# A change to a kernel

A Trainium2 kernel in Tile. Each change is traced through the code before it is run; then its result is given, and at the end why.

## The inputs

From the reference program:

~~~python
D_MODEL = 1024
BATCH = 1
SEQ = 256
DEPTH = 2
CTX_LEN = 256
GRID_W = 64
HEAD_DIM = 64
BRANCH_W = D_MODEL // 2
ATT_HEADS = BRANCH_W // HEAD_DIM
ATT_KV_HEADS = 2
ATT_GROUP = ATT_HEADS // ATT_KV_HEADS
WINDOW = 128
BLOCK = 128
ROPE_BASE = 10000.0
NEG_INF = -1e30
RWKV_HEADS = BRANCH_W // HEAD_DIM
RWKV_W = RWKV_HEADS * HEAD_DIM
W_LORA = 64
A_LORA = 64
G_LORA = 128
DECAY_SCALE = 0.606531
GN_EPS = 64e-5
S5_W = BRANCH_W
S5_GROUP_CH = 16
S5_GROUPS = S5_W // S5_GROUP_CH
S5_STATE = 64
D_FF = 2816
FFN_RES = 0.5
N_BRANCH = 3
N_MOD = 9
ALPHA = (2.0 * DEPTH) ** 0.25
BETA = (8.0 * DEPTH) ** -0.25
LN_EPS = 1e-6
ATT_Q = ATT_HEADS * HEAD_DIM
ATT_KV = ATT_KV_HEADS * HEAD_DIM
ATT_IN = ATT_Q + 2 * ATT_KV
RWKV_IN = 3 * RWKV_W + 2 * W_LORA + A_LORA + G_LORA
N_IN = ATT_IN + RWKV_IN + S5_W + N_BRANCH * D_MODEL
F32 = jnp.float32
kernel_name = 'hybrid_dit_gqa_rwkv7_s5_block'
~~~

The reference program's inputs, by name, type and shape:

~~~text
x: float32 [1, 256, 1024]
c: float32 [1, 1024]
ctx: float32 [1, 256, 1024]
c_ctx: float32 [1024]
w_ada: float32 [2, 1024, 9216]
b_ada: float32 [2, 9216]
ln_g: float32 [2, 3, 1024]
ln_b: float32 [2, 3, 1024]
ffn_w_in: float32 [2, 2, 1024, 5632]
ffn_w_out: float32 [2, 2, 2816, 1024]
w_in: float32 [2, 1024, 6208]
attn_sink: float32 [2, 8]
rwkv_mu: float32 [2, 1856]
rwkv_w0: float32 [2, 2, 512]
rwkv_w2: float32 [2, 2, 64, 512]
rwkv_a0: float32 [2, 512]
rwkv_a2: float32 [2, 64, 512]
rwkv_g2: float32 [2, 128, 512]
rwkv_k_k: float32 [2, 512]
rwkv_k_a: float32 [2, 512]
rwkv_r_k: float32 [2, 8, 64]
rwkv_gn_g: float32 [2, 512]
rwkv_gn_b: float32 [2, 512]
s5_a_re: float32 [2, 2, 32, 64]
s5_a_im: float32 [2, 2, 32, 64]
s5_log_step: float32 [2, 2, 32]
s5_b_re: float32 [2, 32, 64, 16]
s5_b_im: float32 [2, 32, 64, 16]
s5_c_re: float32 [2, 32, 16, 64]
s5_c_im: float32 [2, 32, 16, 64]
s5_d: float32 [2, 512]
s5_glu_w: float32 [2, 512, 512]
s5_glu_b: float32 [2, 512]
branch_proj: float32 [2, 3, 512, 1024]
w_out: float32 [2, 1024, 1024]
~~~

## The kernel

This version passes the check below. Parts that the changes do not touch are left out, as marked.

~~~python
import math
from contextlib import ExitStack, nullcontext
import numpy as np
import concourse.bass as bass
import concourse.tile as tile
from concourse import mybir
from concourse._compat import with_exitstack
F32 = mybir.dt.float32
F32R = mybir.dt.float32r
AF = mybir.ActivationFunctionType
ALU = mybir.AluOpType
PSUM = bass.MemoryType.PSUM
DRAM = bass.MemoryType.DRAM
D = 1024
SEQ = 256
DEPTH = 2
DFF = 2816
NF = DFF // 128
ALPHA = (2.0 * DEPTH) ** 0.25
FFN_RES = 0.5
LN_EPS = 1e-6
P = 128
HIGH = 300
WB, NWA = (3, 3, 3), 5
TAIL, NFIRST, AHEAD = 14, 5, 600
EARLY = ("AR", "BK", "bo", "v", "tm", "glo")
class Ctx:
    def __init__(self, ctx, tc):
        self.tc, self.nc = tc, tc.nc
        nc = self.nc
        self.cp = ctx.enter_context(tc.tile_pool(name="consts", bufs=1))
        self.wp = self.pool(ctx, "w")
        self.up = ctx.enter_context(tc.tile_pool(name="u", bufs=16))
        self.tp = ctx.enter_context(tc.tile_pool(name="tiny", bufs=2))
        self.dp = ctx.enter_context(tc.tile_pool(name="dram", bufs=1, space=DRAM))
        self.uid = 0
        self.mm = None
    def pool(self, es, name, bufs=1):
        return es.enter_context(self.tc.tile_pool(name=name, bufs=bufs, reuse_waits="tile"))
    def pools(self, es, name, slots, wbufs=None):
        self.sp = self.pool(es, f"s_{name}", slots)
        self.more_weights(es, name, wbufs)
    def more_weights(self, es, name, bufs):
        self.wps, self.wi = [(self.wp, WB)], 0
        if bufs:
            self.wps.append((self.pool(es, f"w_{name}"), bufs))
    def psum(self, es, name, nacc, nwide=0):
        self.ps = es.enter_context(self.tc.tile_pool(name=f"ps_{name}", bufs=3, space=PSUM, reuse_waits="tile"))
        self.nacc, self.nwide, self.ntmp = nacc, nwide, 8 - nacc - 2 * nwide
    def wide(self):
        return self.ps.tile([P, 2, 512], F32, name=self.n("pw"), tag="pw", bufs=self.nwide)
    def q(self, tag, bufs):
        return self.qp.tile([P, 512], F32, name=self.n(tag), tag=tag, bufs=bufs)
    def s(self, tag, bufs, dtype=F32):
        pool = self.ep if tag in EARLY else self.sp
        return pool.tile([P, 512], dtype, name=self.n(tag), tag=tag, bufs=bufs)
    def late(self, base, tag="late", bufs=12):
        return self.sp.tile([P, 512], F32, name=self.n(base), tag=tag, bufs=bufs)
    def load_x(self, src, after=None):
        nc, xt = self.nc, []
        for i in range(4):
            xt.append([self.late("x") for _ in range(2)])
            if src[i] is not None:
                for h in range(2):
                    nc.sync.dma_start(xt[i][h], src[i][:, h * 512:h * 512 + 512])
        return xt
    def uslot(self, dtype=F32R, base="u"):
        return self.up.tile([P, 512], dtype, name=self.n(base), tag="u")
    def n(self, base):
        self.uid += 1
        return f"{base}_{self.uid}"
    def slot(self, dtype=F32, base="s"):
        return self.sp.tile([P, 512], dtype, name=self.n(base), tag="s")
    def big(self, n, base):
        return self.sp.tile([P, n], F32, name=self.n(base), tag=base, bufs=1)
    def acc(self):
        return self.ps.tile([P, 512], F32, name=self.n("acc"), tag="acc", bufs=self.nacc)
    def tmp(self):
        return self.ps.tile([P, 512], F32, name=self.n("pt"), tag="pt", bufs=self.ntmp)
    def split_w(self, src, ahead=0):
        with self.tc.high_priority(offset=ahead) if ahead else nullcontext():
            return self.split(src, ahead and self.wi % 2)
    def split(self, src, aside):
        nc = self.nc
        pool, bufs = self.wps[self.wi % len(self.wps)]
        self.wi += 1
        raw, hi, lo = (pool.tile([P, 512], dt, name=self.n(tag), tag=tag, bufs=b)
                       for tag, dt, b in zip(("wr", "wh", "wl"), (F32, F32R, F32R), bufs))
        nc.sync.dma_start(raw.rearrange("p (k n) -> p k n", k=src.shape[1]), src)
        nc.scalar.copy(hi, raw)
        (nc.gpsimd if aside else nc.vector).tensor_tensor(lo, raw, hi.bitcast(F32), ALU.subtract)
        return hi, lo
    def columns(self, w, c, n=P, ahead=0):
        v = w.rearrange("(k p) n -> p k n", p=P)
        out, step = [], 512 // n
        for k0 in range(0, v.shape[1], step):
            hi, lo = self.split_w(v[:, k0:k0 + step, c:c + n], ahead)
            out += [(hi[:, i * n:i * n + n], lo[:, i * n:i * n + n]) for i in range(step)]
        return out
    def mm3(self, ps, wh, wl, xh, xl, first, last):
        nc = self.nc
        with self.tc.issue_after(self.mm) if first and self.mm is not None else nullcontext():
            nc.tensor.matmul(ps, wh, xh, start=first, stop=False)
        nc.tensor.matmul(ps, wh, xl, start=False, stop=False)
        i = nc.tensor.matmul(ps, wl, xh, start=False, stop=last)
        if last:
            self.mm = getattr(i, "ins", i)
    def sum(self, ps, ws, xs):
        for i, (w, x) in enumerate(zip(ws, xs)):
            self.mm3(ps, *w, *x, i == 0, i == len(ws) - 1)
    def rsqrt(self, out, var, eps):
        nc = self.nc
        shape = list(out.shape)
        t = self.tp.tile(shape, F32, name=self.n("rs"), tag="rs")
        e = self.tp.tile(shape, F32, name=self.n("re"), tag="re")
        nc.vector.tensor_scalar(t, var, eps, None, ALU.add)
        nc.gpsimd.memset(e, -0.5)
        nc.gpsimd.tensor_tensor(out, t, e, ALU.pow)
def ada(k, w_ada_l, b_ada_l, cond, groups, dst, rows_dram):
    nc = k.nc
    for chunks in groups:
        ps = k.tmp()
        n = len(chunks)
        m = 32 * n
        bt = k.sp.tile([P, 512], F32, name=k.n("mb"), tag="mb", bufs=1)
        for ci, ch in enumerate(chunks):
            nc.sync.dma_start(bt[32 * ci:32 * ci + 32, :],
                              b_ada_l[ch * 512:(ch + 1) * 512].rearrange("(o n) -> o n", o=1).broadcast_to([32, 512]))
        for kk in range(8):
            for ci, ch in enumerate(chunks):
                w = k.sp.tile([P, 512], F32, name=k.n("wa"), tag="wa", bufs=NWA)
# ... lines 132 to 136 left out
        nc.vector.tensor_tensor(rows[:m], ps[:m], bt[:m], ALU.add)
        for ci, ch in enumerate(chunks):
            nc.sync.dma_start(rows_dram[:, ch * 512:(ch + 1) * 512], rows[32 * ci:32 * ci + 2, :])
        pt = k.tmp()
        for i in range(4):
            nc.tensor.transpose(pt[:, i * P:i * P + m], rows[:m, i * P:(i + 1) * P], k.ident[:m, :m])
        for ci, ch in enumerate(chunks):
            nc.vector.tensor_copy(dst[:, :, ch * 4:ch * 4 + 4].rearrange("p s i -> p i s"),
                                  pt.rearrange("p (i c) -> p i c", i=4)[:, :, 32 * ci:32 * ci + 2])
        yield
def ln_stats(k, halves):
    nc = k.nc
    st = k.tp.tile([P, 2, 6], F32, name=k.n("bs"), tag="bs", bufs=4)
    for i, h in enumerate(halves):
        nc.vector.bn_stats(st[:, i, :], h)
    return ln_aggr(k, st)
def ln_aggr(k, st):
    nc = k.nc
    ag = k.tp.tile([P, 2], F32, name=k.n("ag"), tag="ag", bufs=4)
    nc.vector.bn_aggr(ag, st)
    r = k.tp.tile([P, 1], F32, name=k.n("rstd"), tag="rstd", bufs=4)
    k.rsqrt(r, ag[:, 1:2], LN_EPS)
    return ag, r
class Modulate:
    def __init__(self, k, mods, shift, scale):
        self.k, self.mods, self.shift = k, mods, shift
        self.u = [k.uslot() for _ in range(8)], [k.uslot() for _ in range(8)]
        self.sc1 = k.tp.tile([P, 2, 8], F32, name=k.n("sc1"), tag="sc1")
        k.nc.vector.tensor_scalar(self.sc1, mods[:, :, scale * 8:scale * 8 + 8], 1.0, None, ALU.add)
    def stream(self, s, xt):
        k, nc = self.k, self.k.nc
        nrm = []
        for t in xt:
            ag, r = ln_stats(k, t)
            nb = k.tp.tile([P, 1], F32, name=k.n("nb"), tag="nb", bufs=4)
            nc.vector.scalar_tensor_tensor(nb, ag[:, 0:1], -1.0, r, ALU.mult, ALU.mult)
            nt = [k.slot(base="nrm") for _ in range(2)]
            for h in range(2):
                nc.scalar.activation(nt[h], t[h], AF.Identity, bias=nb, scale=r)
            nrm.append(nt)
        return lambda: self.features(s, nrm)
    def features(self, s, nrm):
        k, nc = self.k, self.k.nc
        sl = slice(s * 256, s * 256 + 256)
        for f in range(8):
            pt = k.tmp()
            for j in range(2):
                nc.tensor.transpose(pt[:, j * P:(j + 1) * P], nrm[j][f // 4][:, (f % 4) * P:(f % 4 + 1) * P], k.ident)
            hi, lo = self.u[0][f][:, sl], self.u[1][f][:, sl]
            sc, sh = self.sc1[:, s, f:f + 1], self.mods[:, s, self.shift * 8 + f:self.shift * 8 + f + 1]
            v = k.sp.tile([P, 256], F32, name=k.n("v"), tag="v", bufs=2)
            nc.scalar.activation(hi, pt[:, :256], AF.Identity, bias=sh, scale=sc)
            if f % 2:
                nc.scalar.activation(v, pt[:, :256], AF.Identity, bias=sh, scale=sc)
            else:
                nc.vector.tensor_scalar(v, pt[:, :256], sc, sh, ALU.mult, ALU.add)
            nc.gpsimd.tensor_tensor(lo, v, hi.bitcast(F32), ALU.subtract)
def bcast_rows(k, src_row, base, halves=(0, 1)):
    out = []
    for h in halves:
        t = k.late(base, *(("gate", 2) if base == "gate" else ()))
        k.nc.scalar.dma_start(t, src_row[h * 512:(h + 1) * 512].rearrange("(o n) -> o n", o=1).broadcast_to([P, 512]))
        out.append(t)
    return out
class Residual:
    def __init__(self, k, xt, gates, g_row, b_row, res):
        self.k, self.xt, self.res = k, xt, res
        self.gates = {(s, h): bcast_rows(k, gates[s], "gate", (h,))[0] for h in range(2) for s in range(len(gates))}
        self.g = bcast_rows(k, g_row, "g_bc")
        self.b = bcast_rows(k, b_row, "b_bc")
        self.st = {}
    def half(self, i, h, ps):
        k, nc = self.k, self.k.nc
        t = k.slot(base="rt")
        nc.vector.scalar_tensor_tensor(t, ps, self.res, self.gates[i // 2, h], ALU.mult, ALU.mult)
        x = self.xt[i][h]
        nc.vector.scalar_tensor_tensor(x, x, ALPHA, t, ALU.mult, ALU.add)
        if i not in self.st:
            self.st[i] = k.tp.tile([P, 2, 6], F32, name=k.n("rbs"), tag="rbs", bufs=6)
        nc.vector.bn_stats(self.st[i][:, h, :], x)
    def finish(self, i):
        k, nc = self.k, self.k.nc
        ag, r = ln_aggr(k, self.st[i])
        for h in range(2):
            x = self.xt[i][h]
            nc.vector.scalar_tensor_tensor(x, x, ag[:, 0:1], self.g[h], ALU.subtract, ALU.mult)
            nc.vector.scalar_tensor_tensor(x, x, r, self.b[h], ALU.mult, ALU.add)
def first_sums(k, w, cols, u, nstream, then):
    k.more_weights(None, None, None)
    sums = [k.acc() for _ in cols]
    for c, ps in zip(cols, sums):
        k.sum(ps[:, :256], k.columns(w, c, ahead=AHEAD), [(h[:, :256], l[:, :256]) for h, l in zip(*u)])
    if then:
        with k.tc.issue_after(k.mm):
            then()
    return sums
def other_sums(k, w, cols, u, sums):
    for c, ps in zip(cols, sums):
        k.sum(ps[:, 256:], k.columns(w, c), [(h[:, 256:], l[:, 256:]) for h, l in zip(*u)])
        yield ps
FFN_COLS = [part * DFF + f * P for f in range(NF) for part in range(2)]
def ffn(k, first, side, before, mods, mrows, base, w1, w2, g_row, b_row, u, close, nstream=2):
    nc = k.nc
    ntok = 256 * nstream
    hh, hl, sums = [], [], {}
    def elementwise(f):
        g, v = (sums.pop(2 * f + part) for part in range(2))
        sg = k.slot(base="sg")
        nc.scalar.activation(sg[:, :ntok], g[:, :ntok], AF.Silu)
        nc.vector.tensor_tensor(sg[:, :ntok], sg[:, :ntok], v[:, :ntok], ALU.mult)
        h_hi, h_lo = k.slot(F32R, "hh"), k.slot(F32R, "hl")
        nc.scalar.copy(h_hi[:, :ntok], sg[:, :ntok])
        nc.gpsimd.tensor_tensor(h_lo[:, :ntok], sg[:, :ntok], h_hi.bitcast(F32)[:, :ntok], ALU.subtract)
        hh.append(h_hi)
        hl.append(h_lo)
        side(f)
    ready = other_sums(k, w1, FFN_COLS, u, first) if nstream > 1 else iter(first)
    for i, c in enumerate(FFN_COLS):
        sums[i] = next(ready) if i < len(first) else drain(gemm_T(k, u, w1, c, ntok))
        if i % 2:
            elementwise(i // 2)
    xt = before()
    gates = [mrows[s, (base + 2) * D:(base + 3) * D] for s in range(nstream)]
    r = Residual(k, xt, gates, g_row, b_row, FFN_RES)
    return down(k, r, hh, hl, w2, nstream, close)
def down(k, r, hh, hl, w, nstream, close):
    nc = k.nc
    wv = w.rearrange("(f p) n -> p f n", p=P)
    nf, nt = len(hh), 2 * nstream
    accs, count = {}, {}
    def load(h, f, ahead=0):
        return k.split_w(wv[:, f:f + 1, h * 512:h * 512 + 512], ahead)
    def products(ws, h, f, tiles):
        for i in tiles:
            n = count[i, h] = count.get((i, h), 0) + 1
            if n == 1:
                accs[i, h] = k.acc()
            tk, ps = slice(i * P, (i + 1) * P), accs[i, h]
            nc.tensor.matmul(ps, hh[f][:, tk], ws[0], start=n == 1, stop=False)
            nc.tensor.matmul(ps, hh[f][:, tk], ws[1], start=False, stop=False)
            nc.tensor.matmul(ps, hl[f][:, tk], ws[0], start=False, stop=n == nf)
        for i in tiles:
            if count[i, h] == nf:
                r.half(i, h, accs[i, h])
    todo = [(h, f) for h in range(2) for f in range(nf)]
    ntail = min(TAIL, 2 * nf) if nstream > 1 else 0
    for t in todo[:2 * nf - ntail]:
        products(load(*t), *t, range(nt))
    tail, kept = todo[2 * nf - ntail:], {}
    for s in range(nstream):
        if s:
            n = len(k.wps) * min(b[1] for _, b in k.wps)
            tail = tail[-n:] + [t for h in (1, 0) for t in tail[:-n] if t[0] == h]
            kept = {t: kept[t] for t in tail[:n]}
        for t in tail:
            if t not in kept:
                kept[t] = load(*t, AHEAD)
            products(kept[t], *t, (2 * s, 2 * s + 1))
        for i in (2 * s, 2 * s + 1):
            r.finish(i)
        then = close(s, r.xt[2 * s:2 * s + 2])
        if then and s < nstream - 1:
            then()
    return then
ATT_IN = 768
DECAY = 0.606531
GN_EPS = 64e-5
C = 64
NCH = 8
PF = dict(mu=0, w0=15, a0=23, kk=27, ka=31, rk=35, gg=39, gb=43, d=47, gl=51)
NPF = 55
def load_pf(k, l, a):
    nc = k.nc
    rows = k.tp.tile([NPF, P], F32, name=k.n("pfr"), tag="pfr", bufs=1)
    v = lambda ap: ap.rearrange("(r p) -> r p", p=P)
    mu = a["rwkv_mu"][l]
    q = [(0, 13, v(mu[0:1664])), (13, 1, v(mu[1664:1792])), (14, 1, v(mu[1728:1856])),
         (15, 8, a["rwkv_w0"][l].rearrange("d (r p) -> (d r) p", p=P)),
         (23, 4, v(a["rwkv_a0"][l])), (27, 4, v(a["rwkv_k_k"][l])), (31, 4, v(a["rwkv_k_a"][l])),
         (35, 4, a["rwkv_r_k"][l].rearrange("(r h) p -> r (h p)", h=2)),
         (39, 4, v(a["rwkv_gn_g"][l])), (43, 4, v(a["rwkv_gn_b"][l])), (47, 4, v(a["s5_d"][l])), (51, 4, v(a["s5_glu_b"][l]))]
    for r, n, ap in q:
        nc.scalar.dma_start(rows[r:r + n, :], ap)
    pt = k.tmp()
    nc.tensor.transpose(pt[:, :NPF], rows, k.ident[:NPF, :NPF])
    pf = k.tp.tile([P, NPF + 19], F32, name=k.n("pf"), tag="pf", bufs=2)
# ... lines 323 to 327 left out
def drain(g):
    while True:
        try:
            next(g)
        except StopIteration as e:
            return e.value
def gemm_T(k, u, w, c, tok=512):
    nc = k.nc
    uh, ul = u
    ws = k.columns(w, c)
    ps = k.acc()
    for kk in range(8):
        k.mm3(ps[:, :tok], *ws[kk], uh[kk][:, :tok], ul[kk][:, :tok], kk == 0, kk == 7)
        if kk % 2 and kk < 7:
            yield tok / 400
    return ps
def shift_mix(k, ps, pf, row, ns=2, tag=None):
    nc = k.nc
    zm = k.qp.tile([P, 2, 258], F32, name=k.n("zm"), tag="zm", bufs=1)
    nc.gpsimd.memset(zm[:, :, 0:1], 0.0)
    nc.gpsimd.memset(zm[:, :, 257:258], 0.0)
    p2 = ps.rearrange("p (s t) -> p s t", s=2)[:, :ns]
    nc.scalar.activation(zm[:, :ns, 1:257], p2, AF.Copy, scale=pf[:, NPF + row:NPF + row + 1])
    o = (k.s if tag[0] in ("v", "glo") else k.q)(*tag)
    o2 = o.rearrange("p (s t) -> p s t", s=2)[:, :ns]
    nc.vector.scalar_tensor_tensor(o2, p2, pf[:, row:row + 1], zm[:, :ns, 0:256], ALU.mult, ALU.add)
    nc.gpsimd.tensor_tensor(o2, o2, zm[:, :ns, 2:258], ALU.add)
    return o
class Rwkv:
    def __init__(self, k, l, a, u, w_in, pf, ctx_out):
        self.k, self.l, self.a, self.u, self.w, self.pf, self.ctx_out = k, l, a, u, w_in, pf, ctx_out
        self.ns = 1 + ctx_out
        self.tok = 256 * self.ns
        self.yd = k.dp.tile([512, 512], F32, name=k.n("rwy"), tag=f"rwy{l}")
    def common(self):
        k, nc, u, pf, tok = self.k, self.k.nc, self.u, self.pf, self.tok
        ps = yield from gemm_T(k, u, self.w, ATT_IN + 1536)
        self.wlo = shift_mix(k, ps, pf, 12, tag=("lo", 2))
        nc.scalar.activation(self.wlo, self.wlo, AF.Tanh)
        ps = yield from gemm_T(k, u, self.w, ATT_IN + 1664)
        self.alo = shift_mix(k, ps, pf, 13, tag=("lo", 2))
        ps = yield from gemm_T(k, u, self.w, ATT_IN + 1728, tok)
        self.glo = shift_mix(k, ps, pf, 14, self.ns, tag=("glo", 1))
        nc.scalar.activation(self.glo[:, :tok], self.glo[:, :tok], AF.Sigmoid)
    def col(self, name, i):
        c = PF[name] + i
        return self.pf[:, c:c + 1]
    def prep(self, p, res):
        k, nc, pf, tok, ns = self.k, self.k.nc, self.pf, self.tok, self.ns
        cs = slice(p * P, (p + 1) * P)
        lw = k.qp.tile([P, 2, P], F32, name=k.n("lw"), tag="lw", bufs=2)
# ... lines 379 to 383 left out
        zr = yield from gemm_T(k, self.u, self.w, ATT_IN + p * P, tok)
        r = shift_mix(k, zr, pf, p, ns, tag=("z", 2))
        yield
        zv = yield from gemm_T(k, self.u, self.w, ATT_IN + 1024 + p * P)
# ... lines 388 to 413 left out
        AR, BK = [], []
        pc = k.tp.tile([P, 2, NCH], F32, name=k.n("pc"), tag="pc", bufs=2)
        ch = lambda ap: ap.rearrange("p (n c) -> p n c", c=C)
        for d in range(2):
# ... lines 418 to 433 left out
            for st in range(2):
# ... lines 435 to 440 left out
                A, B = k.s("AR", 8), k.s("BK", 4)
# ... lines 442 to 451 left out
                ar[st], bk[st] = A, B
            AR.append(ar)
            BK.append(bk)
            yield
        res.update(AR=AR, BK=BK, pc=pc, v=v, bonus=bonus, p=p)
    def front(self, pr):
        k, nc = self.k, self.k.nc
        AR, BK = pr["AR"], pr["BK"]
        G = [[k.sp.tile([P, 8, 128], F32, name=k.n("G"), tag="G", bufs=8) for _ in range(2)] for _ in range(2)]
# ... lines 461 to 474 left out
        sysd = k.dp.tile([2, 16, 64, 64], F32, name=k.n("sysd"), tag="sysd", bufs=2)
# ... lines 476 to 478 left out
        A = k.sp.tile([P, 16, 16], F32, name=k.n("sysA"), tag="sysA", bufs=1)
# ... lines 480 to 483 left out
        T = k.sp.tile([P, 2, 16, 16], F32, name=k.n("sysT"), tag="sysT", bufs=1)
        prd = k.sp.tile([P, 225], F32, name=k.n("sysP"), tag="sysP", bufs=1)
# ... lines 486 to 499 left out
        X0 = k.sp.tile([P, 2, 16, C], F32, name=k.n("X0"), tag="X0", bufs=1)
# ... lines 501 to 503 left out
        for _ in range(4):
            yield 2
    def back(self, pr):
        k, nc = self.k, self.k.nc
        BK, Gv, X0 = pr["BK"], pr["G"], pr["X0"]
        BT, Z = [], []
        for st in range(2):
            for n2 in range(2):
                z = k.s("Z", 4)
                for d in range(2):
# ... lines 514 to 536 left out
                    yield 1
                Z.append(z)
            bt = []
            for h in range(2):
# ... lines 541 to 546 left out
                nc.scalar.copy(t, pb)
                bt.append(t)
                yield 1
            BT.append(bt)
        mb = lambda m: m[:, None, :].broadcast_to([P, 8, C])
        u8 = lambda ap: ap.rearrange("p (u c) -> p u c", c=C)
        X2T = [None, None]
        def mm(lhs, rhs):
            ps = k.tmp()
            for j in range(8):
                for h in range(2):
                    rows = slice(64 * h, 64 * h + 64)
                    nc.tensor.matmul(ps[rows, j * C:(j + 1) * C], lhs(j, h, rows), rhs[rows, j * C:(j + 1) * C],
                                     start=True, stop=True)
            return ps
        def double(st):
            LT = lambda j, h, rows: Gv(8 * st + j, 1 - h)[rows, 0:64]
# ... lines 564 to 586 left out
    def chain(self, pr):
        k, nc = self.k, self.k.nc
        AR, G = pr["AR"], pr["G"]
        o = pr["o"] = k.s("o", 1)
        S = None
        for st in range(2):
            out = st == 1 or self.ctx_out
            for n in range(4):
                Z = pr["Z"][2 * st + n // 2].rearrange("p (n d h c) -> p n d h c", n=2, d=2, h=2)[:, n % 2]
                BT = lambda d, h: pr["BT"][st][h][:, (2 * n + d) * C:(2 * n + d) * C + C]
                u0 = 8 * st + 2 * n
                py = k.tmp()
                for d in range(2):
                    for h in range(2):
                        rows, opp = slice(64 * h, 64 * h + 64), slice(64 - 64 * h, 128 - 64 * h)
                        o_ = py[opp, d * C:(d + 1) * C]
                        if S is not None:
                            nc.tensor.matmul(o_, AR[d][st][rows, n * 128:n * 128 + C], S[rows, d * C:(d + 1) * C],
                                             start=True, stop=False)
                        nc.tensor.matmul(o_, G(u0 + d, h)[rows, 0:64], Z[rows, d, h], start=S is None, stop=True)
                yield 1.5
                Y = k.sp.tile([P, 128], F32, name=k.n("Y"), tag="Y", bufs=2)
# ... lines 609 to 616 left out
                for h in range(2):
                    rows = slice(64 * h, 64 * h + 64)
                    src = pu[rows, :128].rearrange("p (d c) -> p d c", d=2)
                    if h:
                        nc.vector.tensor_scalar(Z[rows, :, 1 - h], src, -1.0, None, ALU.mult)
                    else:
                        nc.scalar.mul(Z[rows, :, 1 - h], src, -1.0)
                yield 1.5
                last = st == 1 and n == 3
                Sn = None
                if not last:
# ... lines 628 to 632 left out
                    Sn = k.sp.tile([P, 128], F32, name=k.n("S"), tag="S", bufs=2)
                    add = pst[:, :128]
                    if S is not None:
                        nc.vector.tensor_tensor(Sn, S, add, ALU.add)
                        add = Sn
# ... lines 638 to 659 left out
                S = Sn
                yield 1.5
    def finish(self, pr):
        k, nc, p, n = self.k, self.k.nc, pr["p"], self.tok
        o = pr["o"]
        pm = k.tmp()
        nc.tensor.matmul(pm[:, :n], k.ones_bd, o[:, :n], start=True, stop=True)
        dv = k.s("tm", 2)
        nc.vector.scalar_tensor_tensor(dv[:, :n], pm[:, :n], -1.0 / 64, o[:, :n], ALU.mult, ALU.add)
        nc.scalar.activation(o[:, :n], dv[:, :n], AF.Square)
        pv = k.tmp()
        nc.tensor.matmul(pv[:, :n], k.ones_bd, o[:, :n], start=True, stop=True)
        nc.scalar.activation(o[:, :n], pv[:, :n], AF.Sqrt, bias=k.epsgn, scale=1.0 / 64)
        nc.vector.reciprocal(o[:, :n], o[:, :n])
        nc.vector.tensor_tensor(dv[:, :n], dv[:, :n], o[:, :n], ALU.mult)
        nc.vector.tensor_scalar(dv[:, :n], dv[:, :n], self.col("gg", p), self.col("gb", p), ALU.mult, ALU.add)
        nc.gpsimd.tensor_tensor(dv[:, :n], dv[:, :n], pr["bonus"][:, :n], ALU.add)
        lg = k.sp.tile([P, P], F32, name=k.n("lg"), tag="lg", bufs=1)
        nc.sync.dma_start(lg, self.a["rwkv_g2"][self.l][:, p * P:(p + 1) * P])
        pg = k.tmp()
        nc.tensor.matmul(pg[:, :n], lg, self.glo[:, :n], start=True, stop=True)
        nc.vector.tensor_tensor(dv[:, :n], dv[:, :n], pg[:, :n], ALU.mult)
        nc.sync.dma_start(self.yd[p * P:(p + 1) * P, :n], dv[:, :n])
    def first(self):
        pr = self.pr = [{} for _ in range(4)]
        yield from self.common()
        yield from self.prep(0, pr[0])
        yield from self.front(pr[0])
        for p in range(2):
            yield from both(self.back(pr[p]), self.prep(p + 1, pr[p + 1]))
            yield from both(self.chain(pr[p]), self.front(pr[p + 1]))
            self.finish(pr[p])
            yield
        yield from both(self.back(pr[2]), self.prep(3, pr[3]))
    def last(self):
        pr = self.pr
        yield from both(self.chain(pr[2]), self.front(pr[3]))
        self.finish(pr[2])
        yield from self.back(pr[3])
        yield from self.chain(pr[3])
        self.finish(pr[3])
        yield
def both(a, b):
    for c in a:
        next(b, None)
        yield c
    yield from b
def split_slot(k, v, n=512):
    nc = k.nc
    hi, lo = k.uslot(), k.uslot()
    nc.scalar.copy(hi[:, :n], v[:, :n])
    nc.gpsimd.tensor_tensor(lo[:, :n], v[:, :n], hi.bitcast(F32)[:, :n], ALU.subtract)
    return hi, lo
def rwkv_consts():
    s = np.arange(128)[:, None] % 64
    t = np.arange(64)[None, :]
    gm = np.concatenate([(s < t), (s <= t)], 1)
    m16 = (s // 32 == t // 32) & (s // 16 % 2 == 1) & (t // 16 % 2 == 0)
    m32 = (s >= 32) & (t < 32)
    ob = (np.arange(128)[:, None] // 64 == np.arange(128)[None, :] // 64)
    anti = s + t == 63
    sm = np.broadcast_to((np.arange(512) % 64 != 0)[None, :], (128, 512))
    return [("ident", np.eye(128)), ("gmask", gm), ("m16", m16), ("m32", m32), ("ones_bd", ob), ("anti", anti), ("scanmask", sm)]
def setup_consts(k, arr, table):
    nc = k.nc
    n = arr.shape[1]
    t = k.cp.tile([P, n], F32, name="cst", tag="cst")
# ... lines 727 to 731 left out
    k.eps12 = k.cp.tile([P, 1], F32, name="eps12", tag="eps12")
    nc.vector.memset(k.eps12, 1e-12)
    k.sysr = [k.dp.tile([2, 64, 32, 64], F32, name=f"sysr{i}", tag=f"sysr{i}") for i in range(2)]
    k.epsgn = k.cp.tile([P, 1], F32, name="epsgn", tag="epsgn")
    nc.vector.memset(k.epsgn, GN_EPS)
L5 = 8
TWO_PI_A = 6.28125
TWO_PI_B = 0.0019350051879882812
TWO_PI_C = 3.019916050561733e-07
RND = 12582912.0
def cmul(nc, e, orr, oi, ar, ai, br, bi, t):
    e.tensor_tensor(orr, ar, br, ALU.mult)
    e.tensor_tensor(t, ai, bi, ALU.mult)
    e.tensor_tensor(orr, orr, t, ALU.subtract)
    e.tensor_tensor(oi, ar, bi, ALU.mult)
    e.tensor_tensor(t, ai, br, ALU.mult)
    e.tensor_tensor(oi, oi, t, ALU.add)
SIN_C = (-0.16666666663883212, 0.008333332769329755, -0.00019841086683807944, 2.75364713121978e-06, -2.4080340105632404e-08)
COS_C = (-0.49999999963991615, 0.04166665936941333, -0.0013888651845764064, 2.4774592409462825e-05, -2.6297764843283154e-07)
EXP_C = (0.5000000013514746, 0.16666666719306192, 0.04166646426204711, 0.008333298345011732, 0.0013933726919490616, 0.0001989938983899484)
def horner(V, out, z, cs):
    V.tensor_scalar(out, z, cs[-1], None, ALU.mult)
    for c in cs[-2::-1]:
        V.scalar_tensor_tensor(out, out, c, z, ALU.add, ALU.mult)
def precise_exp(k, out, x, t1, t2, t3):
    V = k.nc.vector
# ... lines 758 to 769 left out
def s5_tables(k, l, a, res):
    nc = k.nc
    tab = k.dp.tile([P, 32, 5, 128], F32, name=k.n("s5tab"), tag=f"s5tab{l}")
    slot = k.late
# ... lines 774 to 776 left out
    are, aim, mag, th, t1, t2, lr, li = (n6[:64, i] for i in range(8))
# ... lines 778 to 780 left out
    dt = k.tp.tile([64, 1], F32, name=k.n("dt"), tag="dt")
# ... lines 782 to 784 left out
    V, G = nc.vector, nc.gpsimd
    s1 = [k.tp.tile([64, 1], F32, name=k.n("dts"), tag=f"dts{i}") for i in range(3)]
# ... lines 787 to 832 left out
    lo = 1
# ... lines 834 to 844 left out
    for x, src in enumerate((pr, pi)):
# ... lines 846 to 855 left out
    for x, src in ((Br, "s5_b_re"), (Bi, "s5_b_im")):
# ... lines 857 to 860 left out
    CT = []
    for src in ("s5_c_re", "s5_c_im"):
# ... lines 863 to 872 left out
    ed = k.dp.tile([32, 16, 240], F32, name=k.n("s5ed"), tag="s5ed")
    def twice(x, g):
        lhs = k.tp.tile([P, 2, 16], F32, name=k.n("s5l"), tag="l", bufs=6)
        G.tensor_copy(lhs, v3(x)[:, g:g + 1].broadcast_to([P, 2, 16]))
        return lhs.rearrange("p x c -> p (x c)")
# ... lines 878 to 900 left out
        ws = halves(wt)
# ... lines 902 to 909 left out
    def convolution(g0, wo):
        nci = k.tp.tile([P, 2, 16], F32, name=k.n("nci"), tag="l", bufs=6)
# ... lines 912 to 926 left out
        for gi in range(2):
            nc.scalar.dma_start(ed[g0 + gi], e[32 * gi:32 * gi + 16, :240])
    def transposed(g0, ws):
        pt = k.tmp()
        for i in range(4):
            nc.tensor.transpose(pt[:, i * 128:i * 128 + 128], ws[:, i * 128:i * 128 + 128], k.ident)
        nc.scalar.copy(ws, pt)
        for x in range(2):
            nc.sync.dma_start(tab[:, g0:g0 + 2, 1 + x, :], ws[:, x * 256:x * 256 + 256].rearrange("p (g c) -> p g c", g=2))
    done = None
    for g0 in range(0, 34, 2):
# ... lines 938 to 948 left out
class S5:
    def __init__(self, k, l):
        self.k, self.l = k, l
        self.ud = k.dp.tile([8, 512, 64], F32, name=k.n("s5u"), tag="s5u", bufs=1)
        self.yd = k.dp.tile([8, 512, 64], F32, name=k.n("s5y"), tag="s5y", bufs=1)
    def put_u(self, q, ps):
        k, nc = self.k, self.k.nc
        s = k.q("st", 2)
        nc.scalar.copy(s.rearrange("p (t j) -> p t j", t=8), ps.rearrange("p (j t) -> p t j", t=8))
        nc.sync.dma_start(self.ud[:, q * 128:q * 128 + 128, :].rearrange("t p j -> p t j"), s.rearrange("p (t j) -> p t j", t=8))
    def drive(self, tab):
        k, nc = self.k, self.k.nc
        U = k.big(2048, "s5U")
# ... lines 962 to 967 left out
        for blk in range(4):
            gs = slice(blk * 8, blk * 8 + 8)
            ps = k.wide()
            for x in range(2):
                w = k.qp.tile([P, 1024], F32, name=k.n("s5w"), tag="s5w", bufs=3)
# ... lines 973 to 982 left out
    def states(self):
        k, V, x4 = self.k, self.k.nc.vector, self.x4
        l8 = k.l8[self.l]
        for i in range(1, 64):
            t = k.sp.tile([P, 2, 2, 32], F32, name=k.n("s5st"), tag="s5st", bufs=2)
# ... lines 988 to 994 left out
        for blk in range(4):
            n4 = k.sp.tile([P, 1024], F32, name=k.n("s5N"), tag="s5N", bufs=4).rearrange("p (x g j) -> p x g j", x=2, j=64)
# ... lines 997 to 1001 left out
            k.nc.gpsimd.memset(n4[b, :, :, 63:64], 0.0)
            self.n4.append(n4)
        yield
    def read(self, tab):
        k, nc = self.k, self.k.nc
        Y = self.X[:, :2048]
        for blk in range(4):
# ... lines 1009 to 1011 left out
            for gi in range(8):
                if gi == 0:
                    w = []
                    for i in (0, 3, 4):
                        w.append(k.sp.tile([P, 1024], F32, name=k.n("s5r"), tag="s5r", bufs=4))
                        nc.sync.dma_start(w[-1].rearrange("p (g c) -> p g c", g=8), tab[:, blk * 8:blk * 8 + 8, i, :])
                o = ps[:, gi * 64:gi * 64 + 64]
                ws = [t[:, gi * 128:gi * 128 + 128] for t in w]
                nc.tensor.matmul(o, ws[0], self.u3[:, blk * 8 + gi], start=True, stop=False)
                nc.tensor.matmul(o, ws[1], self.n4[blk][:, 0, gi], start=False, stop=False)
                nc.tensor.matmul(o, ws[2], self.n4[blk][:, 1, gi], start=False, stop=True)
            nc.scalar.copy(Y[:, blk * 512:blk * 512 + 512], ps)
            yield 5
# ... lines 1025 to 1029 left out
    def gelu(self, pf):
        k, nc = self.k, self.k.nc
        ge = []
        for q in range(4):
# ... lines 1034 to 1041 left out
            nc.scalar.activation(g.rearrange("p (j t) -> p t j", t=8), t3(yq), AF.Gelu_apprx_tanh)
            ge.append(g)
        return ge
    def glu(self, a, pf, ge, n):
        k, nc, l = self.k, self.k.nc, self.l
        gw = []
        for q in range(4):
            t = k.q("gw", 4)
            nc.sync.dma_start(t, a["s5_glu_w"][l][q * P:(q + 1) * P])
            gw.append(t)
        for q in range(4):
            ps = k.acc()
# ... lines 1054 to 1059 left out
NEG = -8e30
def att_consts():
    d = np.arange(128)
    R = np.zeros((128, 128), np.float32)
# ... lines 1064 to 1078 left out
class Attention:
    def __init__(self, k, l, a, zd, acst, ctx_out):
        self.k, self.l, self.a, self.zd, self.acst, self.ctx_out = k, l, a, zd, acst, ctx_out
        self.yd = k.dp.tile([512, 512], F32, name=k.n("atty"), tag=f"atty{l}")
    def load(self, i, n=512):
        t = self.k.q("attz", 4)
        self.k.nc.sync.dma_start(t[:, :n], self.zd[i * P:(i + 1) * P, :n])
        return t
    def rope(self, t):
        k, nc, cst = self.k, self.k.nc, self.cst
        q = t[:, :256]
        pr = k.wide()[:, 0, :256]
        nc.tensor.matmul(pr, cst["rot"], q, start=True, stop=True)
        s = k.q("rope", 2)
        nc.vector.tensor_tensor(s[:, :256], pr, cst["sin"], ALU.mult)
        nc.gpsimd.tensor_tensor(q, q, cst["cos"], ALU.mult)
        nc.gpsimd.tensor_tensor(q, q, s[:, :256], ALU.add)
    def run(self):
# ... lines 1097 to 1099 left out
        for c, t in ((0, ct[0]), (512, ct[1])):
            w = min(512, self.acst[0].shape[1] - c)
            nc.scalar.dma_start(t[:, :w], self.acst[0][:, c:c + w])
        off = 0
        for name, w in self.acst[1]:
            cst[name] = ct[off // 512][:, off % 512:off % 512 + w]
            off += w
        key, vz = self.load(4), self.load(5)
        sk = k.tp.tile([P, 2, 8], F32, name=k.n("sk"), tag="sk")
        nc.scalar.dma_start(sk[:, 0], a["attn_sink"][l].rearrange("(o h) -> o h", o=1).broadcast_to([P, 8]))
# ... lines 1110 to 1121 left out
        for p in range(4):
            q = self.load(p, nq * P)
            self.rope(q)
            kv = p // 2
            py = k.tmp()
            hs = slice(2 * p, 2 * p + 2)
            for qt in range(nq):
# ... lines 1129 to 1139 left out
                st = k.tp.tile([P, 4, 2], F32, name=k.n("ast"), tag="ast", bufs=4)
                nc.vector.reduce_max(st[:, 0], ps[:, :, :nk], mybir.AxisListType.X)
                nc.vector.scalar_tensor_tensor(st[:, 1], st[:, 0], -0.125, sk[:, 1, hs], ALU.mult, ALU.min)
                pt = [k.q("ap", 6) for _ in range(2)]
                for h in range(2):
# ... lines 1145 to 1163 left out
            yield
def weave(k, main, filler, ratio, drain=True, ahead=HIGH):
    due = 0.0
    while True:
        with k.tc.high_priority(offset=ahead):
            c = next(main, StopIteration)
        if c is StopIteration:
            break
        due += ratio * (1.0 if c is None else c)
        while due > 0:
            c = next(filler, StopIteration)
            if c is StopIteration:
                break
            due -= 1.0 if c is None else c
    if drain:
        for _ in filler:
            pass
class Merge:
    def __init__(self, k, l, a, gd, tok):
        self.k, self.l, self.a, self.gd, self.tok, self.m = k, l, a, gd, tok, []
    def load(self, yd):
        k = self.k
        for p in range(4):
            t = k.q("yu", 3)
            k.nc.sync.dma_start(t[:, :self.tok], yd[p * P:(p + 1) * P, :self.tok])
            yield t
    def branch(self, b, y):
        k, nc, tok = self.k, self.k.nc, self.tok
        parts = []
        for t in y:
            parts.append(split_slot(k, t, tok))
            yield
        first = not self.m
        for f in range(8):
            ws = k.columns(self.a["branch_proj"][self.l, b], f * P)
            sg = k.q("sg", 3)
            nc.scalar.dma_start(sg[:, :tok], self.gd[b * 8 + f, :, :tok])
            ps = k.acc()
            for kk in range(4):
                k.mm3(ps[:, :tok], *ws[kk], parts[kk][0][:, :tok], parts[kk][1][:, :tok], kk == 0, kk == 3)
                if kk == 1:
                    yield tok / 400
            if first:
                self.m.append(k.uslot(F32, "m"))
                nc.vector.tensor_tensor(self.m[f][:, :tok], sg[:, :tok], ps[:, :tok], ALU.mult)
            else:
                nc.vector.tensor_tensor(sg[:, :tok], sg[:, :tok], ps[:, :tok], ALU.mult)
                nc.gpsimd.tensor_tensor(self.m[f][:, :tok], self.m[f][:, :tok], sg[:, :tok], ALU.add)
            yield
MIX_COLS = [2624 + q * P for q in range(4)] + [i * P for i in (4, 5, 0, 1, 2, 3)]
def mixer(k, first, l, a, u, src, mods, mrows, acst, tab, ctx_out, spill):
    nc, tc = k.nc, k.tc
    ns = 1 + ctx_out
    tok = 256 * ns
    w_in = a["w_in"][l]
    zd = k.dp.tile([768, 512], F32, name=k.n("zatt"), tag=f"zatt{l}")
    gd = k.dp.tile([24, P, 512], F32, name=k.n("gates"), tag=f"gates{l}")
# ... lines 1221 to 1224 left out
    def columns():
        ready = other_sums(k, w_in, MIX_COLS, u, first)
        for i, c in enumerate(MIX_COLS):
            n = tok if c < 512 else 512
            ps = next(ready) if i < len(first) else drain(gemm_T(k, u, w_in, c, n))
            if i < 4:
                s5.put_u(i, ps)
                continue
            t = k.q("st", 2)
            nc.vector.tensor_copy(t[:, :n], ps[:, :n])
            nc.sync.dma_start(zd[c:c + P, :n], t[:, :n])
    def gates():
        for i in range(24):
            ps = yield from gemm_T(k, u, w_in, 3136 + i * P, tok)
            t = k.q("st", 2)
            nc.scalar.activation(t[:, :tok], ps[:, :tok], AF.Sigmoid)
            nc.sync.dma_start(gd[i, :, :tok], t[:, :tok])
            yield tok / 400
    def local():
        yield from s5.drive(tab)
        st = s5.states()
        for c in att.run():
            next(st, None)
            next(st, None)
            yield c
        yield from st
        yield from s5.read(tab)
    def project():
        yield from mg.branch(0, mg.load(att.yd))
        ge = s5.gelu(pf)
        yield
        yield from mg.branch(2, s5.glu(a, pf, ge, tok))
    gt = gates()
    with ExitStack() as es:
        k.more_weights(es, f"mix{l}", None)
        with ExitStack() as e2:
            k.sp, k.qp = k.pool(e2, f"s5{l}"), k.pool(e2, f"att{l}")
            columns()
            k.sums.close()
            k.psum(e2, f"mixa{l}", 2, 2)
            weave(k, local(), gt, W0[l], False)
        with ExitStack() as e2:
            k.psum(e2, f"mixr{l}", 2)
            k.sp, k.ep = k.pool(e2, f"rwl{l}"), k.pool(e2, f"rwe{l}")
            rw = Rwkv(k, l, a, u, w_in, pf, ctx_out)
            with ExitStack() as e3:
                k.qp = k.pool(e3, f"prep{l}")
                weave(k, rw.first(), gt, W1[l])
            with ExitStack() as e3:
                k.qp = k.pool(e3, f"proj{l}")
                weave(k, rw.last(), project(), W2[l])
    k.psum(k.sums, f"mixb{l}", 5)
    with ExitStack() as es:
        k.pools(es, f"mixb{l}", 18, (3, 3, 3))
        k.qp = k.pool(es, f"mrg{l}")
        for _ in mg.branch(1, mg.load(rw.yd)):
            pass
        parts = []
        for t in mg.m:
            hi, lo = (k.sp.tile([P, 512], F32R, name=k.n("mp"), tag="mp", bufs=16) for _ in range(2))
            nc.scalar.copy(hi[:, :tok], t[:, :tok])
            nc.gpsimd.tensor_tensor(lo[:, :tok], t[:, :tok], hi.bitcast(F32)[:, :tok], ALU.subtract)
            parts.append((hi, lo))
        gates_ = [mrows[s, 5 * D:6 * D] for s in range(ns)]
        xt = k.load_x(src)
        r = Residual(k, xt, gates_, a["ln_g"][l, 1], a["ln_b"][l, 1], 1.0)
        md = Modulate(k, mods, 6, 7)
        def close(s, x):
            spill(s, x)
            return md.stream(s, x)
        then = down(k, r, [p[0] for p in parts], [p[1] for p in parts], a["w_out"][l], ns, close)
        return md.u, first_sums(k, a["ffn_w_in"][l, 1], FFN_COLS[:NFIRST], md.u, ns, then if ns > 1 else then())
W0, W1, W2 = (0.5, 0.5), (0.3, 0.3), (1.0, 1.0)
def full(tc, cst, acst, a, out):
    nc = tc.nc
    with ExitStack() as ctx:
        k = Ctx(ctx, tc)
        k.sums = ctx.enter_context(ExitStack())
        k.psum(k.sums, "ffa0", 5)
        setup_consts(k, cst[0], cst[1])
        with tc.tile_pool(name="zero", bufs=1, reuse_waits="tile") as zp:
            z = zp.tile([P, 2048], F32, name="zero", tag="zero")
            nc.gpsimd.memset(z, 0.0)
            for t in k.sysr:
                nc.scalar.dma_start(t.rearrange("x s u t -> (x s) (u t)"), z)
        k.l8 = [k.cp.tile([P, 2, 2, 32], F32, name=f"l8_{i}", tag=f"l8_{i}") for i in range(DEPTH)]
        cond = k.cp.tile([P, 8, 32], F32, name="cond", tag="cond")
        cr = k.cp.tile([P, 8, 2], F32, name="cr", tag="cr")
        nc.gpsimd.memset(cond, 0.0)
        nc.sync.dma_start(cr[:, :, 0], a["c"][0].rearrange("(k p) -> p k", p=P))
        nc.sync.dma_start(cr[:, :, 1], a["c_ctx"].rearrange("(k p) -> p k", p=P))
        nc.scalar.activation(cond[:, :, 0:2], cr, AF.Silu)
        mods = [k.cp.tile([P, 2, 72], F32, name=f"mods{i}", tag=f"mods{i}") for i in range(DEPTH)]
        mrows = [k.dp.tile([2, 9 * D], F32, name=f"mrows{i}", tag=f"mrows{i}") for i in range(DEPTH)]
        xd = k.dp.tile([4, P, D], F32, name="xd", tag="xd")
        k.pf = [None] * DEPTH
        tabs = [None] * DEPTH
        def ada_all(l, groups):
            return ada(k, a["w_ada"][l], a["b_ada"][l], cond, groups, mods[l], mrows[l])
        def feats(l):
            k.pf[l] = load_pf(k, l, a)
        A_, B_, C_, D_, E_ = [0, 1, 2, 3], [4, 5, 6, 7], [8, 9, 10, 11], [12, 13, 14, 15], [16, 17]
        FB = ((2, 2, 2), (3, 3, 3))
        xin = [a["x"][0, 0:P], a["x"][0, P:2 * P], a["ctx"][0, 0:P], a["ctx"][0, P:2 * P]]
        xdram = [xd[i] for i in range(4)]
        def spill(s, x):
            for i in range(2):
                for h in range(2):
                    nc.sync.dma_start(xd[2 * s + i][:, h * 512:h * 512 + 512], x[i][h])
        u = None
        for l in range(DEPTH):
            ctx_out = l < DEPTH - 1
            with ExitStack() as es:
                k.pools(es, f"ffa{l}", 46, FB[l] if l else None)
                if l == 0:
                    xt = k.load_x(xin)
                    for _ in ada_all(0, [A_]):
                        pass
                    md = Modulate(k, mods[l], 0, 1)
                    then = [md.stream(s, xt[2 * s:2 * s + 2]) for s in range(2)]
                    then[0]()
                    u = md.u
                    first = first_sums(k, a["ffn_w_in"][l, 0], FFN_COLS[:NFIRST], u, 2, then[1])
                    k.more_weights(es, "ffa0", FB[l])
                feats(l)
                res = {}
                tg = s5_tables(k, l, a, res)
                ag = ada_all(0, [B_, C_, D_, E_]) if l == 0 else iter(())
                def side(f):
                    next(tg, None)
                    next(ag, None)
                    next(ag, None)
                def before(l=l):
                    for _ in ag:
                        pass
                    for _ in tg:
                        pass
                    tabs[l] = res["tab"]
                    with tc.issue_after(getattr(res["last"], "ins", res["last"])):
                        return k.load_x(xdram if l else xin)
                def close(s, x, l=l):
                    if s == 0:
                        close.md = Modulate(k, mods[l], 3, 4)
                    if s == 0 or l < DEPTH - 1:
                        spill(s, x)
                    return close.md.stream(s, x)
                then = ffn(k, first, side, before, mods[l], mrows[l], 0, a["ffn_w_in"][l, 0], a["ffn_w_out"][l, 0], a["ln_g"][l, 0], a["ln_b"][l, 0], u, close)
                u = close.md.u
                first = first_sums(k, a["w_in"][l], MIX_COLS[:NFIRST], u, 2, then)
            src = [xdram[i] if i < 2 or ctx_out else None for i in range(4)]
            u, first = mixer(k, first, l, a, u, src, mods[l], mrows[l], acst, tabs[l], ctx_out, spill)
            with ExitStack() as es:
                k.pools(es, f"ffb{l}", 46, FB[l])
                ag = ada_all(1, [A_, B_, C_, D_, E_]) if l == 0 else iter(())
                def side(f):
                    next(ag, None)
                    next(ag, None)
                def before(l=l):
                    for _ in ag:
                        pass
                    return k.load_x(src)
                def close(s, x, l=l):
                    if l < DEPTH - 1:
                        if s == 0:
                            close.md = Modulate(k, mods[l + 1], 0, 1)
                        spill(s, x)
                        return close.md.stream(s, x)
                    else:
                        for i in range(2):
                            for h in range(2):
                                nc.sync.dma_start(out[i * P:(i + 1) * P, h * 512:h * 512 + 512], x[i][h])
                then = ffn(k, first, side, before, mods[l], mrows[l], 6, a["ffn_w_in"][l, 1], a["ffn_w_out"][l, 1], a["ln_g"][l, 2], a["ln_b"][l, 2], u, close, 1 + ctx_out)
                if ctx_out:
                    u = close.md.u
                    first = first_sums(k, a["ffn_w_in"][l + 1, 0], FFN_COLS[:NFIRST], u, 2, then)
_INS = ['x', 'c', 'ctx', 'c_ctx', 'w_ada', 'b_ada', 'ln_g', 'ln_b', 'ffn_w_in', 'ffn_w_out', 'w_in', 'attn_sink',
        'rwkv_mu', 'rwkv_w0', 'rwkv_w2', 'rwkv_a0', 'rwkv_a2', 'rwkv_g2', 'rwkv_k_k', 'rwkv_k_a', 'rwkv_r_k',
        'rwkv_gn_g', 'rwkv_gn_b', 's5_a_re', 's5_a_im', 's5_log_step', 's5_b_re', 's5_b_im', 's5_c_re', 's5_c_im',
        's5_d', 's5_glu_w', 's5_glu_b', 'branch_proj', 'w_out']
def kernel(**inputs):
    import concourse.bacc as _bacc
    import concourse.tile as _tile
    from concourse.bass_utils import run_bass_kernel_spmd as _run
    nc = _bacc.Bacc("TRN2", target_bir_lowering=False, num_devices=1)
    arrays, args = {}, {}
    def put(name, arr):
        arr = np.ascontiguousarray(arr)
        arrays[f"in_{name}_dram"] = arr
        return nc.dram_tensor(f"in_{name}_dram", arr.shape, mybir.dt.from_np(arr.dtype), kind="ExternalInput").ap()
    for name in _INS:
        args[name] = put(name, inputs[name])
    tables = []
    for name, parts in (("cst", rwkv_consts()), ("acst", att_consts())):
        arr = np.concatenate([np.asarray(p, np.float32) for _, p in parts], 1)
        tables.append((put(name, arr), [(n, p.shape[1]) for n, p in parts]))
    out = nc.dram_tensor("out_0_dram", (1, SEQ, D), F32, kind="ExternalOutput").ap()
    with _tile.TileContext(nc) as tc:
# ... lines 1422 to 1425 left out
~~~

## The check

Each version is built for the chip and then run in the instruction-level simulator with its race detector on. The run must end, and the outputs must be finite and agree with the reference within bounds. A version can fail by a data race, a semaphore race, a deadlock, NaN or inf, wrong values, a read of memory that it has not written, or a refusal by the build. The simulator fills memory that was never written with NaN and refuses most reads of bytes that still belong to an earlier tile. Tile gives a tile its slot at its first write; tiles of one tag take their slots in the order in which the code first writes them, while other ready work may be reordered; a deadlock over slots is found when the kernel is built.

## Change 1, to the kernel above

~~~diff
--- before.py
+++ after.py
@@ -22,7 +22,7 @@
 P = 128
 HIGH = 300
 WB, NWA = (3, 3, 3), 5
-TAIL, NFIRST, AHEAD = 14, 5, 600
+HELD, NFIRST, AHEAD = 8, 5, 600
 EARLY = ("AR", "BK", "bo", "v", "tm", "glo")
 class Ctx:
     def __init__(self, ctx, tc):
@@ -77,14 +77,14 @@
         return self.ps.tile([P, 512], F32, name=self.n("acc"), tag="acc", bufs=self.nacc)
     def tmp(self):
         return self.ps.tile([P, 512], F32, name=self.n("pt"), tag="pt", bufs=self.ntmp)
-    def split_w(self, src, ahead=0):
+    def split_w(self, src, ahead=0, held=False):
         with self.tc.high_priority(offset=ahead) if ahead else nullcontext():
-            return self.split(src, ahead and self.wi % 2)
-    def split(self, src, aside):
+            return self.split(src, ahead and self.wi % 2, held)
+    def split(self, src, aside, held):
         nc = self.nc
         pool, bufs = self.wps[self.wi % len(self.wps)]
         self.wi += 1
-        raw, hi, lo = (pool.tile([P, 512], dt, name=self.n(tag), tag=tag, bufs=b)
+        raw, hi, lo = (self.slot(dt, tag) if held and tag != "wr" else pool.tile([P, 512], dt, name=self.n(tag), tag=tag, bufs=b)
                        for tag, dt, b in zip(("wr", "wh", "wl"), (F32, F32R, F32R), bufs))
         nc.sync.dma_start(raw.rearrange("p (k n) -> p k n", k=src.shape[1]), src)
         nc.scalar.copy(hi, raw)
@@ -258,14 +258,12 @@
     xt = before()
     gates = [mrows[s, (base + 2) * D:(base + 3) * D] for s in range(nstream)]
     r = Residual(k, xt, gates, g_row, b_row, FFN_RES)
-    return down(k, r, hh, hl, w2, nstream, close)
-def down(k, r, hh, hl, w, nstream, close):
+    return down(k, r, hh, hl, w2, nstream, close, HELD)
+def down(k, r, hh, hl, w, nstream, close, nheld):
     nc = k.nc
     wv = w.rearrange("(f p) n -> p f n", p=P)
     nf, nt = len(hh), 2 * nstream
     accs, count = {}, {}
-    def load(h, f, ahead=0):
-        return k.split_w(wv[:, f:f + 1, h * 512:h * 512 + 512], ahead)
     def products(ws, h, f, tiles):
         for i in tiles:
             n = count[i, h] = count.get((i, h), 0) + 1
@@ -278,25 +276,25 @@
         for i in tiles:
             if count[i, h] == nf:
                 r.half(i, h, accs[i, h])
+    nkept = len(k.wps) * min(b[1] for _, b in k.wps)
     todo = [(h, f) for h in range(2) for f in range(nf)]
-    ntail = min(TAIL, 2 * nf) if nstream > 1 else 0
-    for t in todo[:2 * nf - ntail]:
-        products(load(*t), *t, range(nt))
-    tail, kept = todo[2 * nf - ntail:], {}
-    for s in range(nstream):
-        if s:
-            n = len(k.wps) * min(b[1] for _, b in k.wps)
-            tail = tail[-n:] + [t for h in (1, 0) for t in tail[:-n] if t[0] == h]
-            kept = {t: kept[t] for t in tail[:n]}
+    ntail = min(nkept + nheld, 2 * nf)
+    tail = []
+    for j, (h, f) in enumerate(todo):
+        left = len(todo) - j
+        ws = k.split_w(wv[:, f:f + 1, h * 512:h * 512 + 512], 0 if left > ntail else AHEAD, nkept < left <= ntail)
+        if left > ntail:
+            products(ws, h, f, range(nt))
+        else:
+            tail.append((ws, h, f))
+    for i in range(nt):
         for t in tail:
-            if t not in kept:
-                kept[t] = load(*t, AHEAD)
-            products(kept[t], *t, (2 * s, 2 * s + 1))
-        for i in (2 * s, 2 * s + 1):
-            r.finish(i)
-        then = close(s, r.xt[2 * s:2 * s + 2])
-        if then and s < nstream - 1:
-            then()
+            products(*t, (i,))
+        r.finish(i)
+        if i % 2:
+            then = close(i // 2, r.xt[i - 1:i + 1])
+            if then and i < nt - 1:
+                then()
     return then
 ATT_IN = 768
 DECAY = 0.606531
@@ -1275,7 +1273,7 @@
                 weave(k, rw.last(), project(), W2[l])
     k.psum(k.sums, f"mixb{l}", 5)
     with ExitStack() as es:
-        k.pools(es, f"mixb{l}", 18, (3, 3, 3))
+        k.pools(es, f"mixb{l}", 27, (3, 3, 3))
         k.qp = k.pool(es, f"mrg{l}")
         for _ in mg.branch(1, mg.load(rw.yd)):
             pass
@@ -1292,7 +1290,7 @@
         def close(s, x):
             spill(s, x)
             return md.stream(s, x)
-        then = down(k, r, [p[0] for p in parts], [p[1] for p in parts], a["w_out"][l], ns, close)
+        then = down(k, r, [p[0] for p in parts], [p[1] for p in parts], a["w_out"][l], ns, close, 6)
         return md.u, first_sums(k, a["ffn_w_in"][l, 1], FFN_COLS[:NFIRST], md.u, ns, then if ns > 1 else then())
 W0, W1, W2 = (0.5, 0.5), (0.3, 0.3), (1.0, 1.0)
 def full(tc, cst, acst, a, out):
~~~

### Trace

1. The diff, hunk by hunk.
 - Constants: `TAIL` goes and `HELD = 8` comes.
 - `split_w`/`split`: with `held`, `wh` and `wl` come from `self.slot` (pool `sp`, tag "s"), while `wr` stays in the weight pool.
 - `ffn`: passes `HELD` to `down`.
 - `down`: `load` goes. Each weight is loaded once, the last `ntail` are kept, and the tail runs token tile by token tile. `r.finish`, `close` and `then` move with it.
 - `mixer`: tag "s" grows from 18 to 27 slots, and `down` gets `nheld = 6`. PSUM accumulators stay at 5 ("acc") and the "gate" tag stays at 2.

2. New names and operands. `self.slot(dt, tag)` matches `slot(self, dtype=F32, base="s")`. It gives [P, 512] in F32R, the same shape and dtype as the pool tile. ScalarE writes `hi`; VectorE or GpSimd writes `lo`. All of this is in SBUF, which both may write. `products(*t, (i,))` unpacks to `ws, h, f, tiles`. No old caller of `load` or `TAIL` is left in the printed lines.

3. Loop counts, FFN of layer 0. `wps` holds bufs (3,3,3) and (2,2,2), so `nkept = 2*2 = 4` and `ntail = 12` of 44. The first trips, j = 0..31, run at once for tiles 0..3 (h=0 f 0..21, then h=1 f 0..9). j = 32..39 are held and j = 40..43 stay in the weight pools, two in each by the parity of `wi`. The pools have 3 and 2, so they hold. Every (i, h) receives 22 products: `start` falls on n == 1 and `stop` on n == nf.

4. Does tag "s" run out there? hh and hl of f 10..21 take 24, and held weights take 16: 40 of 46. Six remain for `rt` and four `nrm`, which is enough.

5. The same in `ffa1`: FB[1] is (3,3,3), so nkept = 6 and ntail = 14. Live tiles are 28 of hh/hl and 16 held, 44 of 46. `md.stream(0)` wants four `nrm`, and only two are free. Could this be a cycle? `features` for f = 0 needs `nrm[1][0]`, so it cannot free `nrm[0][0]`. The remaining slots come free after the products of i = 3. Those matmuls need only loaded weights, hh/hl and accumulators (2,1) and (3,1), which have had banks since the head. They take no "s" slot, and ready work may be scheduled ahead of the blocked transposes. That gives a stall in the intended overlap, not a cycle. `ffb1` has no `nrm`, because its `close` returns None.

6. PSUM in the FFN. Accumulators (0..3, 0) take four banks. (0,1) takes the fifth. (1,1) takes a bank that `r.half` has emptied after h=0 f=21. All h=0 halves precede the h=1 products in code, so this closes. Each accumulator is a whole bank, so a `start` clears no other group's bits; the Trainium skill's PSUM page makes the zero region the one 2 KiB bank, on the written quadrants.

7. Space in `mixb`, in bytes per partition. "s" is 27*2048 = 55296, mp 32768, late 24576, gate 4096 and v 2048: 118784 in all. `w_mixb` 18432, `w` 18432, `u` 32768 and `mrg` (yu 3, sg 3) 12288 bring it to 200704. The passing `ffb0` has 46*2048 + 24576 + 4096 + 2048 = 124928, mb 2048, wa 10240, weight pools 12288 + 18432 and u 32768: also 200704 before its left-out lines. Consts and tiny are common to both, and that phase is built today, so the growth fits.

8. Mixer, layer 0: nf = 8, nt = 4, 16 weights. nkept = 6, nheld = 6, ntail = 12. The head is h=0 f 0..3 for all tiles, opening accumulators (0..3, 0). The tail is h=0 f 4..7 and then h=1 f 0..7, walked for i = 0, then 1, 2, 3. "s" carries 12 held slots of 27, leaving 15. Accumulator (0,1) takes bank five, and (1,1) takes the bank of (0,0) after `half(0,0)`. Both close.

9. The order of `r.half` is now (0,0), (0,1), (1,0), (1,1), (2,0), and so on. Formerly stream 0 ran each weight for both tiles: (0,0), (1,0), (0,1), (1,1). Which buffers feed it? `self.gates = {(s, h): ... for h in range(2) for s in range(len(gates))}` writes gates in the order (0,0), (1,0), (0,1), (1,1) in (s, h). `bcast_rows` gives them `("gate", 2)`, so four tiles share two slots.
 - The first two DMAs fill both slots: gate (s0,h0) and gate (s1,h0).
 - Gate (s0,h1) needs one slot back.
 - Gate (s0,h0) is read by `half(0,0)` and `half(1,0)`, since the key is `i // 2, h`. It is released only after both.
 - Gate (s1,h0) is read by `half(2,0)` and `half(3,0)`, later still.

10. Can `half(1,0)` run before `half(0,1)`? Its products could be hoisted: accumulator (1,0) is already open and the weights are loaded. Its first instruction, though, is `nc.vector.scalar_tensor_tensor(t, ps, self.res, self.gates[i // 2, h], ...)`, with `t = k.slot(base="rt")`. That is the first write of a tile of tag "s". `half(0,1)` comes earlier in code and first writes its own `rt` of the same tag. First writes of one tag keep code order, so `rt` of (1,0) must follow `rt` of (0,1). The latter reads gate (s0,h1). The cycle is:
 - `rt` of (0,1) waits for the DMA of gate (s0,h1);
 - that DMA waits for the release of gate (s0,h0) or (s1,h0);
 - either release needs an `rt` write of `half(1,0)` or later;
 - that write waits behind `rt` of (0,1).
 The 15 spare "s" slots do not help, because the block is the order and the two gate slots.

11. Does the FFN have the same cycle? There `half(0..3, 0)` all run in the head at h=0 f=21, before any (i,1), so both h=0 gates are freed in time. Mixer of layer 1 has ns = 1 and two gates in all, so it fits. Only layer 0's mixer closes the loop. The old walk there did stream 0's h=0 halves first, which released gate (s0,h0) for (s0,h1). Gate (s1,h1) could then take the slot of (s0,h1) after stream 0.

12. Remaining places. `then` is called after i = 1 when nt = 4 and is returned at the last tile, as callers expect for both stream counts. `r.finish(i)` follows both halves of tile i.

13. Weighing: the tight "s" count in `ffa1` stalls but has a way out. The gate cycle in the layer 0 mixer has none under the stated order of first writes, whatever the timing. The forecast is a deadlock over slots, found when the kernel is built.

Verdict before the run: it deadlocks (chance of passing: 8 in 100).

### Result

The version deadlocked.

~~~text
DeadlockException: Deadlock detected!
Tile re_2692_12771 (needed by I-12773, InstMemset from kernel.py::117) is waiting for a slot of tag 're' of pool 'tiny' (bufs=2); all of that tag's slots are held by re_2679_12694, re_2687_12752.
Tile gate_2597_12466 (needed by I-12467, InstDMACopy from kernel.py::198) is waiting for a slot of tag 'gate' of pool 's_mixb0' (bufs=2); all of that tag's slots are held by gate_2595_12462, gate_2596_12464.
Tile wr_2854_13476 (needed by I-13479, InstDMACopy from kernel.py::89) is waiting for a slot of tag 'wr' of pool 'w_ffb0' (bufs=2); all of that tag's slots are held by wr_2831_13373, wr_2837_13409.
Tile wh_2832_13374 (needed by I-13377, InstTensorCopy from kernel.py::90) is waiting for a slot of tag 'wh' of pool 'w_ffb0' (bufs=2); all of that tag's slots are held by wh_2807_13265, wh_2813_13301.
Tile wh_2758_13014 (needed by I-13017, InstTensorCopy from kernel.py::90) is waiting for a slot of tag 'wh' of pool 'w' (bufs=3); all of that tag's slots are held by wh_2655_12609, wh_2661_12621, wh_2667_12633.
Tile wr_2766_13055 (needed by I-13058, InstDMACopy from kernel.py::89) is waiting for a slot of tag 'wr' of pool 'w' (bufs=3); all of that tag's slots are held by wr_2757_13013, wr_2760_13019, wr_2763_13049.
Tile acc_2722_12871 (needed by I-12872, InstMatmult from kernel.py::273) is waiting for a slot of tag 'acc' of pool 'ps_mixb0' (bufs=5); all of that tag's slots are held by acc_2624_12506, acc_2625_12510, acc_2626_12514, acc_2674_12661, acc_2682_12719.
If the tiles on a line above must be live at the same time, raise bufs= for their tag or give some of them another tag.
  line 1419, in kernel: with _tile.TileContext(nc) as tc:
~~~

## Trying a fix

Step 10 found it: gate_2597, stuck at I-12467, is its gate (s0,h1), and gate_2595 and gate_2596 hold pool `s_mixb0`'s two slots. The repair must load both stream 0 gates before any of stream 1. Reordering the loads in `Residual` does that without SBUF growth.

~~~diff
--- before.py
+++ after.py
@@ -202,5 +202,5 @@
     def __init__(self, k, xt, gates, g_row, b_row, res):
         self.k, self.xt, self.res = k, xt, res
-        self.gates = {(s, h): bcast_rows(k, gates[s], "gate", (h,))[0] for h in range(2) for s in range(len(gates))}
+        self.gates = {(s, h): bcast_rows(k, gates[s], "gate", (h,))[0] for s in range(len(gates)) for h in range(2)}
         self.g = bcast_rows(k, g_row, "g_bc")
         self.b = bcast_rows(k, b_row, "b_bc")
~~~

In the mixer, (0,0) and (0,1) are resident for tiles 0 and 1; `half(1,0)` and `half(1,1)` then free both slots for stream 1. In the FFN, `half(1,0)` frees a slot for (1,0), and `half(3,0)` frees one for (1,1), so two slots suffice there too. No space is added. The remaining risk is a later phase that the deadlock hid, chiefly the 44 of 46 "s" slots in `ffa1`; its matmuls of tiles 2 and 3 need no new slot. Chance of passing: 86 in 100.

The patched version passed the check.

The run confirms that the reordered loads build and that the outputs agree with the reference; the patched version was not run on a chip. The patch cures the fault for the check and keeps the whole change. In the FFN, gate (s1,h0) can now load only after `half(1,0)`. "The repair must load both stream 0 gates" is too strong: a third "gate" slot would also break the cycle, if room were made for it.

## Why change 1 failed

The rule that decides the case is printed under the check: tiles of one tag are first written in code order. A consumer that writes such a tag is therefore held to code order, even where its own operands are ready, so a tile of a small ring must not wait for a slot that only a consumer behind its own reader can free. Before the change, stream 0's walk took both its h=0 halves before any h=1 half, so gate (s0,h0) gave up its slot before gate (s0,h1) was needed.

On a chip. The build stops while the instructions are being ordered, so no program exists and nothing reaches a chip.

The trace in hindsight. Steps 9 and 10 decided it and hold. The sums of step 7 recount to 200704 bytes each, and no space refusal appeared in the run of the patched version. The "acc" line fits step 8: its five holders are likely (1,0), (2,0), (3,0), (0,1) and (1,1), with (2,1) waiting. The patched version keeps `HELD` 8, the 27 slots and the same `ffa1` walk, and it passes, which settles the doubt of step 5. Step 11 holds for the old gate order; the run shows that the FFN walk also closes with the new one.

To carry over. When a loop is regrouped, list the new order in which a small-`bufs` operand is last read against the order in which its tiles are first written, and include the code-order rule of any tag that the consumers also write.
